# A change to a kernel

A Trainium2 kernel in raw Bass. Each change is traced through the code before it is run; then its result is given, and at the end why.

## The inputs

From the reference program:

~~~python
D_MODEL = 2048
BATCH = 1
SEQ = 256
DEPTH = 1
DEC_BATCH = 8
DEC_SEQ = 1
PAST_LEN = 2048
PAGE_SIZE = 128
MIX_WIDTH = D_MODEL
GLA_WIDTH = MIX_WIDTH // 2
RWKV_WIDTH = MIX_WIDTH - GLA_WIDTH
GLA_HEADS = 4
GLA_DV = GLA_WIDTH // GLA_HEADS
GLA_DK = GLA_DV // 2
GLA_KEY_WIDTH = GLA_HEADS * GLA_DK
GLA_GATE_RANK = 16
GLA_GATE_NORMALIZER = 16.0
GLA_CHUNK = 64
RWKV_HEAD = 64
RWKV_HEADS = RWKV_WIDTH // RWKV_HEAD
RWKV_W_RANK = 64
RWKV_A_RANK = 64
RWKV_G_RANK = 128
GLA_SPLITS = (GLA_KEY_WIDTH, GLA_KEY_WIDTH, GLA_WIDTH, GLA_GATE_RANK, GLA_WIDTH)
RWKV_SPLITS = (RWKV_WIDTH, RWKV_W_RANK, RWKV_WIDTH, RWKV_WIDTH, RWKV_A_RANK, RWKV_G_RANK)
GLA_COLS = sum(GLA_SPLITS)
RWKV_COLS = sum(RWKV_SPLITS)
IN_COLS = GLA_COLS + RWKV_COLS
N_GROUPS = 4
EXPERTS_PER_GROUP = 8
TOP_K_IN_GROUP = 2
EXPERT_FF = 512
NORM_EPS = 1e-6
GLA_NORM_EPS = 1e-5
RWKV_GN_EPS = 64e-5
kernel_name = 'hymba_gla_rwkv7_hmoe_adaln'
~~~

The reference program's inputs, by name, type and shape:

~~~text
x_prompt: float32 [1, 256, 2048]
x_sample: float32 [8, 1, 2048]
state_gla: float32 [1, 8, 4, 128, 256]
state_rwkv: float32 [1, 8, 16, 64, 64]
state_shift: float32 [1, 8, 3328]
c_prompt: float32 [1, 2048]
c_sample: float32 [8, 2048]
w_ada: float32 [1, 2048, 12288]
b_ada: float32 [1, 12288]
norm_mix: float32 [1, 2048]
norm_ffn: float32 [1, 2048]
w_in: float32 [1, 2048, 6416]
gla_gate_w2: float32 [1, 16, 512]
gla_gate_b: float32 [1, 512]
gla_norm: float32 [1, 256]
rwkv_mu: float32 [1, 3328]
rwkv_w0: float32 [1, 1024]
rwkv_w2: float32 [1, 64, 1024]
rwkv_a0: float32 [1, 1024]
rwkv_a2: float32 [1, 64, 1024]
rwkv_g2: float32 [1, 128, 1024]
rwkv_k_k: float32 [1, 1024]
rwkv_k_a: float32 [1, 1024]
rwkv_r_k: float32 [1, 16, 64]
rwkv_gn_w: float32 [1, 1024]
rwkv_gn_b: float32 [1, 1024]
w_out: float32 [1, 2048, 2048]
w_router_group: float32 [1, 2048, 4]
w_router_expert: float32 [1, 2048, 32]
w_exp_gate: float32 [1, 4, 8, 2048, 512]
w_exp_up: float32 [1, 4, 8, 2048, 512]
w_exp_down: float32 [1, 4, 8, 512, 2048]
norm_final: float32 [2048]
w_ada_final: float32 [2048, 4096]
b_ada_final: float32 [4096]
~~~

## The kernel

This version passes the check below. Parts that the changes do not touch are left out, as marked.

~~~python
from contextlib import ExitStack
import numpy as np
import concourse.bass as bass
from concourse import mybir
F32 = mybir.dt.float32
F32R = mybir.dt.float32r
I32 = mybir.dt.int32
ALU = mybir.AluOpType
ACT = mybir.ActivationFunctionType
AX = mybir.AxisListType
P = 128
D = 2048
KD = D // P
NP_ = 256
NS = 8
NT = NP_ + NS
TC = NP_ // P
COND = 1 + NS
CPAD = 32
BANK = 512
# ... lines 21 to 28 left out
NG, NE, FF = 4, 8, 512
NEXP = NG * NE
SLOT = 64
CAP = SLOT - NS
PASSES = -(-NP_ // CAP)
RING = 4096
MIX_SLOTS, MOE_SLOTS = 4, 6
STEPS = 6
NPAIRS = NEXP // 2
# ... lines 38 to 44 left out
M_SH1, M_SC1, M_GT1, M_SH2, M_SC2, M_GT2, M_SHF, M_SCF = range(8)
def hymba_layer(nc, x_prompt, x_sample, state_gla, state_rwkv, state_shift, c_prompt, c_sample,
# ... lines 47 to 52 left out
    with ctx:
        sems = {}
        def S(name):
            if name not in sems:
                sems[name] = ctx.enter_context(nc.semaphore(name))
            return sems[name]
# ... lines 59 to 71 left out
        def once(name):
            for sem, steps in ONCE.items():
                if name in steps.split():
                    return S(sem), steps.split().index(name) + 1
            raise KeyError(name)
        def sb(name, cols, rows=P, dt=F32):
            return ctx.enter_context(nc.sbuf_tensor(name, [rows, cols], dt))
        sizes = (("ring", (MOE_SLOTS - 1) * RING + KD * NT), ("ht", KD * NT), ("g2", 1024), ("pj", NTILE * NT))
        with ExitStack() as parts:
            ring_r, ht_r, g2_r, pj_r = (parts.enter_context(nc.sbuf_tensor(f"{name}_parts", [P, cols], F32R))
                                  for name, cols in sizes)
        ring, ht_flat, g2, pj_flat = (sb(name, cols) for name, cols in sizes)
        ta = ring[:, MIX_SLOTS * RING:MOE_SLOTS * RING]
        tb = ring[:, 2 * RING:MIX_SLOTS * RING]
        xt_flat = sb("xt", KD * NT)
        xt = xt_flat[:].rearrange("p (k n) -> p k n", n=NT)
        ht = ht_flat[:].rearrange("p (k n) -> p k n", n=NT)
        pj = pj_flat[:].rearrange("p (k n) -> p k n", n=NT)
        mod = sb("mod", 8 * KD * COND)[:].rearrange("p (s k n) -> p s k n", s=8, n=COND)
        vecs = sb("vecs", V_END)
        ident = sb("ident", P)
# ... lines 93 to 111 left out
        pb = [ctx.enter_context(nc.psum_tensor(f"pb{i}", [P, BANK], F32)) for i in range(8)]
# ... lines 113 to 185 left out
        at = [0]
        def room(cols):
            at[0] += cols
            return pj_flat[:, at[0] - cols:at[0]]
        lg_t = room(NT)[0:NG + NEXP]
        lg = room(3 * 36).rearrange("p (c n) -> p c n", n=36)
        comb = room(3 * 34).rearrange("p (c e) -> p c e", e=NEXP + 2)
        slots = room(TC * 34).rearrange("p (c e) -> p c e", e=NEXP + 2)
        wide = room(3 * NEXP).rearrange("p (c g e) -> p c g e", g=NG, e=NE)
        pick, le, oh_1, oh_2 = (room(3 * NE).rearrange("p (c e) -> p c e", e=NE) for _ in range(4))
        g_exp, oh_g = (room(3 * NG).rearrange("p (c g) -> p c g", g=NG) for _ in range(2))
        top_g, top_1, top_2, least, e2, w_1, w_2 = (room(3) for _ in range(7))
        most_f, most = room(1), room(1).bitcast(I32)
        h_tok = room(TC * D).rearrange("p (c k r) -> p c k r", c=TC, r=P)
# ... lines 200 to 217 stand in the diff
        own_w = comb[:, TC, :]
        eight = misc[:, 384:392]
        acc_s = misc[:, 392:520].rearrange("p (k n) -> p k n", n=NS)
        ms_tok = misc[:, 520:523]
        root_in = misc[:, 523:524]
        ms_all, rs_own = misc[:, 520:532], misc[:, 524:532]
        sh_rows, shs_rows = ht_flat[:, 0:D], ht_flat[:, D:D + P]
# ... lines 225 to 232 left out
        def slot(s):
            return ring[:, s * RING:(s + 1) * RING]
# ... lines 235 to 243 left out
        IN_DEST = [*range(24), TWA, TG7, *range(TK7, TK7 + 8), *range(TR, TR + 8), *range(TV7, TV7 + 8)]
# ... lines 245 to 260 left out
        block = ctx.enter_context(nc.Block())
# ... lines 262 to 264 left out
            def __call__(self, ins):
                self.n += 1
                ins.then_inc(self.sem, 1)
                self.eng.wait_ge(self.sem, self.n)
# ... lines 269 to 279 stand in the diff
        GS_BANKS = (2, 3, 4, 5)
        X_BANKS = (4, 5)
        EARLY = 2 * KD
        EARLY_AT = (TR * NT, TV7 * NT, TK7 * NT)
        EARLY_PER_TILE = (0, 1, 2, 1, 2, 1, 2, 1, 2, 2, 2, 1, 2, 2, 1, 2, 2, 1, 2, 2, 1)
        GROUPS = [slice(c * CH, (c + 1) * CH) for c in range(NCH)] + [slice(NP_, NT)]
# ... lines 286 to 292 left out
        def y_end(b):
            if b < 8:
                cols = slice((b // 2) * BANK, (b // 2 + 1) * BANK)
                return y_tok[:, b % 2, cols], sh_rows[:, cols], b % 2
            return ys_all, shs_rows, TC
        def own(x):
            return x.rearrange("p k (q s) -> p k q s", q=2)[:, :, :, NS:SLOT]
        PIECES = 8
        R2_SLOTS = (1, 2, 0)
        OUT_SLOTS = (0, 1, 2, 3)
        LEVELS = 8
        @block.sync
        def _(sp):
            def ada_load(sec):
                src = ada_src(sec)
                for i in range(8):
                    rnd, s = 2 * sec + i // 4, i % 4
                    if rnd > 0:
                        sp.wait_ge(S("ring_free"), MIX_SLOTS * (rnd - 1) + s + 1)
# ... lines 312 to 326 left out
            def in_unit(u):
# ... lines 328 to 331 left out
                else:
                    first, col = ((13, 1088), (17, 0), (21, 2112))[(u - 13) // 4]
# ... lines 334 to 351 left out
            def ada_load2(weights, sec, at, peeled=0, pieces=range(PIECES)):
                for i in pieces:
# ... lines 354 to 359 left out
                    src = weights[:, bass.ds(at * D, D)].rearrange("(k p) c -> p k c", p=P)
# ... lines 361 to 364 left out
            for tile, part, col, width in SHIFT_PARTS:
                at = tile * P + part
                sp.dma_start(ss_prompt[0, :, col:col + width], shift_out[0:1, at:at + width]).then_inc(S("ss_out"), 16)
# ... lines 368 to 373 left out
            def out_load(i):
                s = out_slot(i)
                if i >= 4:
                    sp.wait_ge(S("out_ps"), 2 * (i - 4) + 2)
# ... lines 378 to 383 left out
                sp.dma_start(slot(s).rearrange("p (k c) -> p k c", c=256),
                             w_out[0, :, i * 256:(i + 1) * 256].rearrange("(k p) c -> p k c", p=P))\
                    .then_inc(S(f"ring_full{s}"), 16)
            for i in range(8):
                out_load(i)
# ... lines 389 to 410 stand in the diff
                expert_load(0, step, step - 2)
            with sp.Fori(1, NPAIRS) as i:
                for step in range(STEPS):
                    expert_load(i, step, i * STEPS + (step - 2))
            sp.wait_ge(*once("cap_ready"))
            count = sp.value_load(most[0:1, 0:1], min_val=0, max_val=NP_)
            with sp.If(count > CAP):
                with sp.Fori(1, PASSES) as ps:
# ... lines 419 to 421 left out
            for b in (0, 1, 2, 3, 4, 5, 6, 7):
                if b in END_DVE:
                    sp.wait_ge(S("yo_d"), END_DVE.index(b) + 1)
                else:
                    sp.wait_ge(S("yo_p"), END_ACT.index(b) + 1)
                cols = slice((b // 2) * BANK, (b // 2 + 1) * BANK)
                sp.dma_start(y_prompt[0, (b % 2) * P:(b % 2 + 1) * P, cols], y_tok[:, b % 2, cols]).then_inc(S("y_out"), 16)
# ... lines 429 to 433 left out
        def _(pool):
# ... lines 435 to 452 left out
            for tile, part, col, width in SHIFT_PARTS:
                at = tile * P + part
                pool.dma_start(shift_row[:, at:at + width], state_shift[0, :, col:col + width])\
                    .then_inc(S("shift_in"), 16)
            pool.dma_start(gl_w, w_in[0, :, D:D + GATE_RANK].rearrange("(k p) c -> p k c", p=P)).then_inc(S("shift_in"), 16)
# ... lines 458 to 503 left out
            for first, last in ((0, 7), (7, 14), (14, 16)):
                at = (pj_flat[:, TWA * NT:TWA * NT + 252], pj_flat[:, TGL * NT:TGL * NT + 252], rstd[:, 0:72])[first // 7]
                at = at.rearrange("p (k c) -> p k c", c=NG + NEXP)
# ... lines 507 to 525 left out
            STEPS = 20
# ... lines 527 to 600 left out
        def _(act):
# ... lines 602 to 612 left out
            for g, group in enumerate(rows):
                at = 0
# ... lines 615 to 649 left out
            def upper(q):
                for k in range(4 * q, 4 * q + 4):
                    act.activation(ht[:, k, 0:NP_], ht[:, k, 0:NP_], ACT.Identity, bias=mod[:, M_SH1, k, 0:1],
                                   scale=gscale[:, k, 0:1]).then_inc(S("h_act"), 1)
# ... lines 654 to 661 left out
            def evac(t):
                act.wait_ge(S("in_ps"), t + 1)
                src, d = pb[t % 2][:, 0:NT], IN_DEST[t]
# ... lines 665 to 789 left out
            def rate_out(first, n):
                for i in range(first, first + n):
                    t = i % 8
                    act.wait_ge(S("rs_ps"), i + 1)
                    dst, at = ((t0, V_W0), (rb, V_A0))[i // 8]
# ... lines 795 to 877 left out
            for c in range(NCH):
# ... lines 879 to 906 left out
                for hf in range(2):
                    act.wait_ge(S("ck_sa"), c * 2 + (hf + 1))
                    act.copy(sa[:, 4 * hf:4 * hf + 4, :], eight(P_BANKS[hf])[:, 0:4, :]).then_inc(S("ck_sae"), 1)
                act.wait_ge(S("ck_y"), c * 2 + 2)
                act.copy(y8[:, :, c * CH:(c + 1) * CH], eight(3)).then_inc(S("ck_yev"), 1)
            act.wait_ge(*once("sr_ps"))
            act.copy(sr_new, eight(0)).then_inc(once("sr_evac")[0], 1)
            def out_weight_hi(t):
                s, m = out_slot(t // 2), t % 2
                act.wait_ge(S(f"ring_full{s}"), out_loads(t // 2))
                if t >= 2:
                    act.wait_ge(S("out_ps"), t - 1)
                act.copy(w_hi[:, m], weight_tile(ring, s, m)).then_inc(S("w_hi"), 1)
            def x_out(k):
                act.wait_ge(S("xT_ps"), KD + k + 1)
                act.copy(xt[:, k, 0:NP_], pb[X_BANKS[k % 2]][:, 0:NP_]).then_inc(S("xT_evac"), 1)
# ... lines 923 to 935 left out
            def mid_parts(k):
# ... lines 937 to 940 left out
                act.activation(sq_mid[k % 2], xt[:, k, :], ACT.Square).then_inc(S("sq_mid"), 1)
# ... lines 942 to 963 left out
            act.copy(lg_t, pb[6][0:NG + NEXP, 0:NT]).then_inc(once("lg_evac")[0], 1)
            mid_out(KD - 1)
            def tokens_out(c):
                act.wait_ge(*once("rs_mid"))
                act.wait_ge(S("h2t_evac"), KD)
                act.activation(h_tok[:, c], h_tok[:, c], ACT.Identity, scale=ms_tok[:, c:c + 1]).then_inc(S("h_norm"), 1)
# ... lines 970 to 975 left out
            def sh_out(b):
                act.wait_ge(S("sh_ps"), b + 1)
                if b < 4:
                    act.copy(sh_rows[:, b * BANK:(b + 1) * BANK], pb[3 + b % 4][:]).then_inc(S("sh_evac"), 1)
                else:
# ... lines 981 to 1021 stand in the diff
                with act.Fori(1, PASSES) as ps:
                    moe_act(ps)
            act.activation(root_in, root_in, ACT.Sqrt)
            for k in range(KD):
                act.wait_ge(S("m_done"), k + 1)
                act.activation(sq_end[:, k, 0:NP_], xt[:, k, 0:NP_], ACT.Square).then_inc(S("sq_end"), 1)
                act.activation(u_end[:, k, 0:NP_], xt[:, k, 0:NP_], ACT.Identity, scale=gscale[:, k, 0:1])\
                    .then_inc(S("u_act"), 1)
            act.wait_ge(*once("x2_s"))
            act.activation(sq_end[:, :, NP_:NT], xt[:, :, NP_:NT], ACT.Square).then_inc(once("sq_s")[0], 1)
# ... lines 1032 to 1043 left out
        def _(dve):
# ... lines 1045 to 1066 left out
            def rms_start(n):
                dve.wait_ge(S("ms_ps"), n)
                dve.tensor_scalar(rstd, pb[0][:, 0:NT], 1.0 / D, EPS, ALU.mult, ALU.add).then_inc(S("ms_sum"), 1)
# ... lines 1070 to 1082 left out
            def ada(sec):
                n = sec
                dve.wait_ge(S("ada_tr"), n + 1)
                src = pb[6][:].rearrange("p (j g r) -> p g j r", j=4, g=4)[:, :, :, 0:COND]
# ... lines 1087 to 1116 left out
            def evac(t):
                src, d = pb[t % 2], IN_DEST[t]
# ... lines 1119 to 1185 left out
            def level_select(l):
                dve.wait_ge(S("lv_ps"), l + 1)
                src = [pb[2 + 2 * (l % 2) + i][:].rearrange("p (h n) -> p h n", n=P) for i in range(2)]
# ... lines 1189 to 1252 left out
            for a in range(2):
                first = CPAD - NS + 4 * a
# ... lines 1255 to 1488 left out
            for i in range(2):
                ks = slice(8 + 4 * i, 12 + 4 * i)
                dve.wait_ge(S("o_hi"), i + 2)
                dve.tensor_tensor(ht_lo[:, ks, :], ht[:, ks, :], ht_hi[:, ks, :].bitcast(F32), ALU.subtract)\
                    .then_inc(S("out_lo"), 1)
            dve.wait_ge(S("consts"), N_CONSTS + N_MASKS + 1 + N_STATE + 5)
# ... lines 1495 to 1503 stand in the diff
                dve.tensor_tensor(weight_tile(ring_r, s, m), weight_tile(ring, s, m), w_hi[:, m].bitcast(F32),
                                  ALU.subtract).then_inc(S("w_lo_d"), 1)
            for t in range(KD):
                dve.wait_ge(S("out_ps"), t + 1)
                dve.wait_ge(S("xT_evac"), KD + t + 1)
                b = pb[t % 4]
                dve.scalar_tensor_tensor(out=xt[:, t, 0:NP_], in0=b[:, 0:NP_], scalar=mod[:, M_GT1, t, 0:1],
                                         in1=xt[:, t, 0:NP_], op0=ALU.mult, op1=ALU.add)
                dve.wait_ge(S("x1"), t)
                link(dve.tensor_tensor(tmp_s, b[:, NP_:NT], mod[:, M_GT1, t, 1:COND], ALU.mult))
                dve.tensor_tensor(xt[:, t, NP_:NT], xt[:, t, NP_:NT], tmp_s, ALU.add).then_inc(S("x1"), 1)
# ... lines 1515 to 1549 left out
            dve.tensor_tensor(e2, top_2, top_1, ALU.subtract).then_inc(once("rt_d2")[0], 1)
# ... lines 1551 to 1562 left out
            dve.tensor_tensor(wide, oh_1.unsqueeze(2).to_broadcast([P, 3, NG, NE]), by_g, ALU.mult).then_inc(once("routed")[0], 1)
# ... lines 1564 to 1573 left out
            dve.tensor_copy(most[:, 0:1], most_f).then_inc(once("cap_ready")[0], 1)
            link(dve.scalar_tensor_tensor(out=sl, in0=pb[1][:, 0:2 * NEXP].rearrange("p (c e) -> p c e", e=NEXP),
                                          scalar=float(NS + 1), in1=wide.rearrange("p c g e -> p c (g e)")[:, 0:TC],
                                          op0=ALU.add, op1=ALU.mult))
            link(dve.tensor_scalar(sl, sl, -1.0, None, ALU.add))
# ... lines 1579 to 1599 stand in the diff
                    dve.memset(own_w, 0.0).then_inc(S("m_next"), 1)
                    dve.wait_ge(S("m_next"), ps)
                    dve.wait_ge(S("m_ga"), ps * GA)
                moe_dispatch(ps * 17, 0)
                if isinstance(ps, int):
                    dve.tensor_copy(shs_in.rearrange("p (b k) -> p k b", k=KD), mod[:, M_SHF, :, 1:COND])\
# ... lines 1606 to 1635 stand in the diff
                with dve.Fori(1, PASSES) as ps:
                    moe_dve(ps)
            for k in range(KD):
                dve.wait_ge(S("m_last"), k + 1)
                out = pb[LAST_BANKS[k % 3]]
                dve.tensor_tensor(acc_s[:, k, :], acc_s[:, k, :], out[:, NP_:NT], ALU.add)
                dve.scalar_tensor_tensor(out=xt[:, k, 0:NP_], in0=out[:, 0:NP_], scalar=mod[:, M_GT2, k, 0:1],
                                         in1=xt[:, k, 0:NP_], op0=ALU.mult, op1=ALU.add).then_inc(S("m_done"), 1)
# ... lines 1644 to 1652 left out
            dve.tensor_tensor(xt[:, :, NP_:NT], xt[:, :, NP_:NT], acc_s, ALU.add).then_inc(once("x2_s")[0], 1)
# ... lines 1654 to 1667 left out
            dve.tensor_scalar(ms_tok[:, TC:3], pb[7][:, TC:3], 1.0 / D, EPS, ALU.mult, ALU.add).then_inc(once("rss_sum")[0], 1)
# ... lines 1669 to 1673 left out
            dve.wait_ge(S("sh_evac"), 5)
# ... lines 1675 to 1683 left out
        def _(pe):
# ... lines 1685 to 1729 left out
            def x_turn(q):
                for k in range(4 * q, 4 * q + 4):
                    if k >= 4:
                        pe.wait_ge(S("xT_evac"), k - 3)
                    bank = pb[2 + k % 4]
# ... lines 1735 to 1793 left out
            def level(l):
# ... lines 1795 to 1799 left out
                for i in range(1 if l == 0 else 2):
                    for h in range(GLA_H):
                        ks, qs = (0, 1) if l == 0 else (i, i)
# ... lines 1803 to 1834 left out
            def sample_out(j):
                h, a = j // 2, j % 2
                pe.wait_ge(S("gs_s"), j + 1)
                for g in range(4):
                    at = NP_ + 4 * a + g
# ... lines 1840 to 2264 left out
            def mid_turn(k):
# ... lines 2266 to 2269 left out
                pe.transpose(pb[7][0:NS, NP_:NP_ + P], u_mid[k % 2][:, NP_:NT], ident[:]).then_inc(S("h2t_ps"), 1)
# ... lines 2271 to 2280 left out
            for t in range(KD):
# ... lines 2282 to 2294 left out
                out_tile(t, 8 if t < 2 or t == KD - 1 else 0).then_inc(S("out_ps"), 1)
# ... lines 2296 to 2307 left out
            def sh_turn(b):
                if b >= 4:
                    pe.wait_ge(S("sh_evac"), b - 3)
                    last = pe.transpose(pb[3 + b % 4][:, 0:P], shs_in, ident[:])
                else:
                    for j in range(4):
                        last = pe.matmul(pb[3 + b % 4][:, j * P:(j + 1) * P],
                                         mod[:, M_SHF, 4 * b + j, 0:1].to_broadcast([P, P]), ident[:], start=True, stop=True)
                last.then_inc(S("sh_ps"), 1)
# ... lines 2317 to 2324 left out
            for b in range(2, 4):
                sh_turn(b)
            pe.wait_ge(*once("routed"))
            m = [wide[:, c].rearrange("p g e -> p (g e)") for c in range(TC)]
            pe.matmul(pb[1][:, 0:NEXP], mstrict[:], m[0], start=True, stop=True)
            pe.matmul(pb[1][:, NEXP:2 * NEXP], ones[:], m[0], start=True, stop=False)
            pe.matmul(pb[1][:, NEXP:2 * NEXP], mstrict[:], m[1], start=False, stop=True)
# ... lines 2332 to 2437 stand in the diff
                return last
            def last_quad(j):
                pe.wait_ge(S("sq_quad"), 3 * j + 3)
# ... lines 2441 to 2444 left out
            def last_turn(b):
# ... lines 2446 to 2450 left out
                if b >= 6:
                    before = b - 6
                    if before in END_DVE:
                        pe.wait_ge(S("yo_d"), END_DVE.index(before) + 1)
                    else:
                        pe.wait_ge(S("yo_a"), END_ACT.index(before) + 1)
                if c == TC:
                    last = pe.transpose(pb[END_BANKS[b % 6]][:, 0:P], us_all, ident[:])
                else:
                    for j in range(4):
                        last = pe.transpose(pb[END_BANKS[b % 6]][:, j * P:(j + 1) * P], u_end[:, 4 * q + j, c * P:(c + 1) * P], ident[:])
                last.then_inc(S("yo_ps"), 1)
            for k in range(KD):
                last_scatter(k)
# ... lines 2465 to 2471 stand in the diff
            last_quad(2)
            for k in range(12, KD):
                last = last_squares(k)
# ... lines 2475 to 2499 left out
    for name, shape in _OUTS:
# ... lines 2501 to 2505 left out
~~~

## The check

Each version is built for the chip and then run in the instruction-level simulator with its race detector on. The run must end, and the outputs must be finite and agree with the reference within bounds. A version can fail by a data race, a semaphore race, a deadlock, NaN or inf, wrong values, a read of memory that it has not written, or a refusal by the build. The simulator fills memory that was never written with NaN and refuses most reads of bytes that still belong to an earlier tile.

## Change 1, to the kernel above

~~~diff
--- before.py
+++ after.py
@@ -200,18 +200,19 @@
         xg = room(KD * P).rearrange("p (k s) -> p k s", s=P)
         sg_at = at[0]
         sg = room(FF)
-        sg_in_rows = sg.rearrange("p (r c) -> p c r", c=FF // P)
-        hid_t = room(FF).rearrange("p (c s) -> p c s", s=P)
-        disp = room(TC * P).rearrange("p (c s) -> p c s", c=TC)
-        w_slot = room(1)
-        y_hi, y_lo = (pj_r[:, at[0] + i * D:at[0] + (i + 1) * D] for i in range(2))
+        sg2 = sg.rearrange("p (e f) -> p e f", e=2)
+        sg_in_rows = sg.rearrange("p (e r c) -> p e c r", e=2, c=FF // P)
+        hid_t = room(FF).rearrange("p (e c s) -> p e c s", e=2, s=SLOT)
+        disp = room(TC * 2 * P).rearrange("p (c e a s) -> p c e a s", c=TC, e=2, a=2)
+        w_slot = room(2)
+        y_hi, y_lo = (pj_r[:, at[0] + i * D:at[0] + (i + 1) * D].rearrange("p (e n f) -> p e n f", e=2, n=2) for i in range(2))
         hs_tok = xg.rearrange("p k s -> p (k s)")[0:NS].rearrange("p (k r) -> p k r", r=P)
         mid_at = pj_flat[:, sg_at:sg_at + 5 * NT]
         u_mid = [mid_at[:, i * NT:(i + 1) * NT] for i in range(2)]
         sq_mid = [mid_at[:, (2 + i) * NT:(3 + i) * NT] for i in range(2)]
         sq_acc = mid_at[:, 4 * NT:5 * NT]
         assert at[0] + 2 * D <= NTILE * NT
-        pwt = g2_r[:, 0:NT]
+        pwt = g2_r[:, 0:2 * NT].rearrange("p (e n) -> p e n", e=2)
         h2s = misc[:, 0:KD * NS].rearrange("p (k n) -> p k n", n=NS)
         slot_no = misc[:, 128:256].rearrange("p (a s) -> p a s", a=2)
         own_slot = misc[0:NS, 256:384]
@@ -269,11 +270,19 @@
         def levels(flat, size):
             v = flat.rearrange("p (b n) -> p b n", n=size)
             return v, v[:, :, size // 2 - 1:size // 2].to_broadcast([P, GLA_H * NP_ // size, size])
-        GA, XG = 4 * NPAIRS + 2, 2 * NPAIRS + 1
+        GA, XG = 4 * NPAIRS + 4, 2 * NPAIRS + 2
         counts = {}
-        def moe_slot(step, q):
-            return (2, 0, 4)[step % 3] + q
+        STEP_GATE = (0, 2)
+        STEP_UP = (1, 4)
+        STEP_DOWN = (3, 5)
+        def wide_slot(step):
+            return ring[:, step % 3 * 2 * RING:(step % 3 + 1) * 2 * RING]
         GATHER_BANKS = (7, 0, 1, 7)
+        FIRST_BANKS = (7, 2, 4, 6)
+        SCATTER_GROUPS = [(8 * n + j, 8 * n + 4 + j, 8 * n + j + 1, 8 * n + 5 + j) for n in range(2) for j in (0, 2)]
+        def y_block(y, k, e):
+            r = slice(SLOT * (k // 4 % 2), SLOT * (k // 4 % 2) + SLOT)
+            return r, y[r, e, k // 8, k % 4 * P:(k % 4 + 1) * P]
         MS_BANKS = (4, 5, 0, 1)
         LAST_BANKS = (0, 1, 2)
         GO_BANKS = (3, 4, 5, 2)
@@ -389,22 +398,17 @@
             sp.wait_ge(*once("sr_ps"))
             sp.wait_ge(S("ck_s"), 2 * NCH)
             def expert_load(pair, step, freed=None):
-                for q in range(2):
-                    s = moe_slot(step, q)
-                    if freed is not None:
-                        sp.wait_ge(S("m_step"), freed)
-                    elif s < MIX_SLOTS:
-                        sp.wait_ge(S("out_ps"), 8 + 2 * OUT_SLOTS.index(s) + 2)
-                    else:
-                        sp.wait_ge(S("out_ps"), KD)
-                    half, w = step % 2, (w_exp_gate, w_exp_up, w_exp_down)[step // 2]
-                    src = w[0].rearrange("g e a b -> (g e) a b")[bass.ds(pair * 2 + q, 1)]
-                    if step < 4:
-                        src = src.rearrange("o (p k) f -> p (o k) f", p=P)[:, 8 * half:8 * half + 8, :]
-                    else:
-                        src = src.rearrange("o (p k) f -> p (o k) f", p=P)[:, 2 * half:2 * half + 2, :]
-                    sp.dma_start(slot(s).rearrange("p (k f) -> p k f", f=src.shape[2]), src)\
-                        .then_inc(S(f"m_full{s}"), 16)
+                if freed is not None:
+                    sp.wait_ge(S("m_step"), freed)
+                elif step == 0:
+                    sp.wait_ge(S("out_ps"), 12)
+                else:
+                    sp.wait_ge(S("out_ps"), KD)
+                w, e = [(w, e) for w, steps in ((w_exp_gate, STEP_GATE), (w_exp_up, STEP_UP), (w_exp_down, STEP_DOWN))
+                        for e, at in enumerate(steps) if at == step][0]
+                src = w[0].rearrange("g e a b -> (g e) a b")[bass.ds(pair * 2 + e, 1)].rearrange("o (p k) f -> p (o k) f", p=P)
+                sp.dma_start(wide_slot(step).rearrange("p (k f) -> p k f", f=src.shape[2]), src)\
+                    .then_inc(S(f"m_full{step % 3}"), 16)
             for step in range(3):
                 expert_load(0, step)
             for step in range(3, STEPS):
@@ -981,41 +985,52 @@
                     act.copy(shs_rows, pb[3 + b % 4][:, 0:P]).then_inc(S("sh_evac"), 1)
             for b in range(4):
                 sh_out(b)
-            def moe_gather_out(ga, b):
+            def moe_gather_out(ga, b, bank):
                 act.wait_ge(S("m_ga"), ga + (b + 1))
                 for j in range(4):
                     k = 4 * b + j
                     last = act.activation(own(xg[:, k:k + 1, :]),
-                                          own(pb[GATHER_BANKS[b]][:, j * P:(j + 1) * P].rearrange("p (k s) -> p k s", s=P)),
+                                          own(pb[bank][:, j * P:(j + 1) * P].rearrange("p (k s) -> p k s", s=P)),
                                           ACT.Identity, bias=shx[:, k, 0:1])
                 last.then_inc(S("m_xga"), 1)
+            def moe_pair(t, ga):
+                def gate_out(e):
+                    act.wait_ge(S("m_step"), t * STEPS + STEP_GATE[e] + 1)
+                    act.activation(sg2[:, e], pb[0][:, e * 256:(e + 1) * 256], ACT.Silu).then_inc(S("m_sg"), 1)
+                def hidden_out(e):
+                    act.wait_ge(S("m_hp"), t * 2 + e + 1)
+                    act.copy(hid_t[:, e], pb[6][:, e * 256:(e + 1) * 256].rearrange("p (c s) -> p c s", s=SLOT))\
+                        .then_inc(S("m_ht"), 1)
+                def down_out(e):
+                    for n in range(2):
+                        if n == 0:
+                            act.wait_ge(S("m_yb"), t * 2 + e + 1)
+                        else:
+                            act.wait_ge(S("m_step"), t * STEPS + STEP_DOWN[e] + 1)
+                        act.copy(y_hi[:, e, n, :], pb[2 + 2 * e + n][:]).then_inc(S("m_yh"), 1)
+                gate_out(0)
+                act.wait_ge(S("m_wt"), t + 1)
+                act.copy(pwt[:, :, 0:NP_], pb[7][:].rearrange("p (e n) -> p e n", e=2)).then_inc(S("m_wte"), 1)
+                hidden_out(0)
+                gate_out(1)
+                down_out(0)
+                moe_gather_out(ga + 4, 0, GATHER_BANKS[0])
+                hidden_out(1)
+                moe_gather_out(ga + 4, 2, GATHER_BANKS[2])
+                down_out(1)
             def moe_act(ps):
-                moe_gather_out(ps * GA, 0)
+                moe_gather_out(ps * GA, 0, FIRST_BANKS[0])
+                moe_gather_out(ps * GA, 2, FIRST_BANKS[2])
                 if isinstance(ps, int):
                     sh_out(4)
-                    act.activation(y_hi, xt[:, 0:8, 0:NP_], ACT.Copy, scale=0.0)
-                    for n in range(4):
-                        act.activation(y_lo[:, n * BANK:(n + 1) * BANK], xt[:, 0:2, 0:NP_], ACT.Copy, scale=0.0)\
-                            .then_inc(S("m_yl"), 1)
-                if isinstance(ps, int):
                     act.wait_ge(*once("cap_ready"))
                     counts["act"] = act.value_load(most[0:1, 0:1], min_val=0, max_val=NP_)
-                with act.Fori(0, NPAIRS) as i:
-                    t = ps * NPAIRS + i
-                    moe_gather_out(ps * GA + i * 4, 2)
-                    act.wait_ge(S("m_step"), t * STEPS + 2)
-                    act.activation(sg, pb[0][:], ACT.Silu).then_inc(S("m_sg"), 1)
-                    act.wait_ge(S("m_wt"), t + 1)
-                    act.copy(pwt[:, 0:NP_], pb[7][:, 0:NP_]).then_inc(S("m_wte"), 1)
-                    moe_gather_out(ps * GA + i * 4 + 4, 0)
-                    act.wait_ge(S("m_hp"), t + 1)
-                    act.copy(hid_t, pb[6][:].rearrange("p (c s) -> p c s", s=P)).then_inc(S("m_ht"), 1)
-                    for n in range(4):
-                        if n < 3:
-                            act.wait_ge(S("m_yb"), t * 3 + n + 1)
-                        else:
-                            act.wait_ge(S("m_step"), t * STEPS + 6)
-                        act.copy(y_hi[:, n * BANK:(n + 1) * BANK], pb[2 + n][:]).then_inc(S("m_yh"), 1)
+                    moe_pair(0, 0)
+                    with act.Fori(1, NPAIRS) as i:
+                        moe_pair(i, i * 4)
+                else:
+                    with act.Fori(0, NPAIRS) as i:
+                        moe_pair(ps * NPAIRS + i, ps * GA + i * 4)
             moe_act(0)
             count = counts["act"]
             with act.If(count > CAP):
@@ -1495,9 +1510,9 @@
             dve.memset(lg, 0.0)
             dve.memset(slots, -1.0)
             dve.memset(comb, 0.0)
-            for c in range(TC):
-                dve.tensor_scalar(pwt[:, c * P:(c + 1) * P], ident[:], 0.0, None, ALU.mult)
-            link(dve.tensor_tensor(pwt[:, NP_:NT], ident[:, 0:NS], ident[:, SLOT:SLOT + NS], ALU.add))
+            for e in range(2):
+                last = dve.tensor_tensor(pwt[:, e, NP_:NT], ident[:, 0:NS], ident[:, SLOT:SLOT + NS], ALU.add)
+            link(last)
             def out_weight_lo(t):
                 dve.wait_ge(S("w_hi"), IN_TILES + t + 1)
                 s, m = out_slot(t // 2), t % 2
@@ -1579,21 +1594,46 @@
             def moe_dispatch(n, t):
                 for q in range(2):
                     for c in range(TC):
-                        last = dve.tensor_scalar(disp[:, c, q * SLOT:(q + 1) * SLOT], slot_no[:, 0, :],
+                        last = dve.tensor_scalar(disp[:, c, q], slot_no,
                                                  slots[:, c, bass.ds(t * 2 + q, 1)], None, ALU.is_equal)
                 last.then_inc(S("m_dp"), 1)
-            def moe_gather_out(ga, b):
+            def moe_gather_out(ga, b, bank):
                 dve.wait_ge(S("m_ga"), ga + (b + 1))
-                dve.tensor_tensor(own(xg[:, 4 * b:4 * b + 4, :]), own(pb[GATHER_BANKS[b]][:].rearrange("p (k s) -> p k s", s=P)),
+                dve.tensor_tensor(own(xg[:, 4 * b:4 * b + 4, :]), own(pb[bank][:].rearrange("p (k s) -> p k s", s=P)),
                                   shx[:, 4 * b:4 * b + 4, 0:1].unsqueeze(3).to_broadcast([P, 4, 2, CAP]), ALU.add)\
                     .then_inc(S("m_xgd"), 1)
             def moe_add(t):
-                for k in range(KD):
-                    dve.wait_ge(S("m_sc"), t * KD + (k + 1))
-                    out = pb[2 + k % 4]
-                    dve.tensor_tensor(acc_s[:, k, :], acc_s[:, k, :], out[:, NP_:NT], ALU.add)
-                    dve.scalar_tensor_tensor(out=xt[:, k, 0:NP_], in0=out[:, 0:NP_], scalar=mod[:, M_GT2, k, 0:1],
-                                             in1=xt[:, k, 0:NP_], op0=ALU.mult, op1=ALU.add).then_inc(S("m_add"), 1)
+                for g, ks in enumerate(SCATTER_GROUPS):
+                    for i, k in enumerate(ks):
+                        dve.wait_ge(S("m_sc"), (t - 1) * NE + (2 * g + i // 2 + 1))
+                        out = pb[2 + i]
+                        dve.tensor_tensor(acc_s[:, k, :], acc_s[:, k, :], out[:, NP_:NT], ALU.add)
+                        dve.scalar_tensor_tensor(out=xt[:, k, 0:NP_], in0=out[:, 0:NP_], scalar=mod[:, M_GT2, k, 0:1],
+                                                 in1=xt[:, k, 0:NP_], op0=ALU.mult, op1=ALU.add).then_inc(S("m_add"), 1)
+            def moe_pair(t, i, n, ga, first=False):
+                def hidden(e):
+                    dve.wait_ge(S("m_sg"), t * 2 + e + 1)
+                    dve.wait_ge(S("m_step"), t * STEPS + STEP_UP[e] + 1)
+                    dve.scalar_tensor_tensor(out=sg2[:, e], in0=sg2[:, e], scalar=w_slot[:, e:e + 1],
+                                             in1=pb[1][:, e * 256:(e + 1) * 256], op0=ALU.mult, op1=ALU.mult)\
+                        .then_inc(S("m_hid"), 1)
+                def down_lo(e):
+                    for b in range(2):
+                        dve.wait_ge(S("m_yh"), t * 4 + 2 * e + b + 1)
+                        dve.tensor_tensor(y_lo[:, e, b, :], pb[2 + 2 * e + b][:], y_hi[:, e, b, :].bitcast(F32), ALU.subtract)\
+                            .then_inc(S("m_yl"), 1)
+                if not first:
+                    moe_add(t)
+                dve.wait_ge(S("m_wt"), t + 1)
+                dve.tensor_copy(w_slot, pb[6][:, 0:2]).then_inc(S("m_ws"), 1)
+                moe_dispatch(n + 1, i + 1)
+                dve.wait_ge(S("m_ws"), t + 1)
+                hidden(0)
+                down_lo(0)
+                hidden(1)
+                moe_gather_out(ga + 4, 1, GATHER_BANKS[1])
+                moe_gather_out(ga + 4, 3, GATHER_BANKS[3])
+                down_lo(1)
             def moe_dve(ps):
                 if not isinstance(ps, int):
                     dve.tensor_scalar(sl, sl, -float(CAP), None, ALU.add)
@@ -1606,30 +1646,16 @@
                         .then_inc(once("shs_in_ready")[0], 1)
                     dve.scalar_tensor_tensor(out=gscale[:, :, :], in0=mod[:, M_SCF], scalar=1.0, in1=vec(V_NFIN, KD, COND),
                                              op0=ALU.add, op1=ALU.mult)
-                moe_gather_out(ps * GA, 1)
+                moe_gather_out(ps * GA, 1, FIRST_BANKS[1])
+                moe_gather_out(ps * GA, 3, FIRST_BANKS[3])
                 if isinstance(ps, int):
                     counts["dve"] = dve.value_load(most[0:1, 0:1], min_val=0, max_val=NP_)
-                with dve.Fori(0, NPAIRS) as i:
-                    t = ps * NPAIRS + i
-                    moe_gather_out(ps * GA + i * 4, 3)
-                    moe_add(t)
-                    dve.wait_ge(S("m_wt"), t + 1)
-                    for q in range(2):
-                        r = slice(SLOT * q, SLOT * q + SLOT)
-                        last = dve.tensor_copy(w_slot[r, :], pb[6][r, q:q + 1])
-                    last.then_inc(S("m_ws"), 1)
-                    moe_dispatch(ps * 17 + i + 1, i + 1)
-                    dve.wait_ge(S("m_ws"), t + 1)
-                    dve.wait_ge(S("m_sg"), t + 1)
-                    dve.wait_ge(S("m_step"), t * STEPS + 4)
-                    dve.scalar_tensor_tensor(out=sg, in0=sg, scalar=w_slot, in1=pb[1][:], op0=ALU.mult, op1=ALU.mult)\
-                        .then_inc(S("m_hid"), 1)
-                    moe_gather_out(ps * GA + i * 4 + 4, 1)
-                    for n in range(4):
-                        dve.wait_ge(S("m_yh"), t * 4 + n + 1)
-                        cols = slice(n * BANK, (n + 1) * BANK)
-                        dve.tensor_tensor(y_lo[:, cols], pb[2 + n][:], y_hi[:, cols].bitcast(F32), ALU.subtract)\
-                            .then_inc(S("m_yl"), 1)
+                    moe_pair(0, 0, 0, 0, first=True)
+                    with dve.Fori(1, NPAIRS) as i:
+                        moe_pair(i, i, i, i * 4)
+                else:
+                    with dve.Fori(0, NPAIRS) as i:
+                        moe_pair(ps * NPAIRS + i, i, ps * 17 + i, ps * GA + i * 4)
             moe_dve(0)
             count = counts["dve"]
             with dve.If(count > CAP):
@@ -2332,106 +2358,164 @@
             pe.matmul(pb[1][:, 2 * NEXP:3 * NEXP], ones[:], m[0], start=True, stop=False)
             pe.matmul(pb[1][:, 2 * NEXP:3 * NEXP], ones[:], m[1], start=False, stop=True).then_inc(once("rk_ps")[0], 1)
             pe.wait_ge(*once("cap_ready"))
-            def moe_gather(b):
-                bank = pb[GATHER_BANKS[b]]
+            def moe_gather(b, bank):
                 for j in range(4):
                     for c in range(TC):
-                        last = pe.matmul(bank[:, j * P:(j + 1) * P], h_tok[:, c, 4 * b + j, :], disp[:, c, :],
+                        last = pe.matmul(pb[bank][:, j * P:(j + 1) * P], h_tok[:, c, 4 * b + j, :], disp[:, c, :, 0, :],
                                          start=(c == 0), stop=(c == TC - 1))
                 last.then_inc(S("m_ga"), 1)
-            def scatter_tile(k):
-                out = pb[2 + k % 4][:, 0:NT]
-                pe.matmul(out, y_lo[:, k * P:(k + 1) * P], pwt, start=True, stop=False)
-                return pe.matmul(out, y_hi[:, k * P:(k + 1) * P], pwt, start=False, stop=True)
-            def moe_scatter(t, ks):
-                for k in ks:
-                    if k >= 4:
-                        pe.wait_ge(S("m_add"), t * KD + (k - 3))
-                    scatter_tile(k).then_inc(S("m_sc"), 1)
-            def moe_step(t, step):
-                for q in range(2):
-                    s = moe_slot(step, q)
-                    pe.wait_ge(S(f"m_full{s}"), (t * 2 + step // 3 + 1) * 16)
-                if step < 4:
-                    w = [slot(moe_slot(step, q)).rearrange("p (k f) -> p k f", f=FF) for q in range(2)]
-                    for j in range(8):
-                        k = step % 2 * 8 + j
-                        for q in range(2):
-                            last = pe.matmul(pb[step // 2][SLOT * q:SLOT * q + SLOT, :], xg[:, k, SLOT * q:SLOT * q + SLOT],
-                                             w[q][:, j, :], start=(k == 0), stop=(k == KD - 1))
+            def moe_scatter(t, g):
+                ks = SCATTER_GROUPS[g]
+                for a in range(2):
+                    for n, (e, y) in enumerate([(e, y) for e in range(2) for y in (y_lo, y_hi)]):
+                        for i in (2 * a, 2 * a + 1):
+                            r, block = y_block(y, ks[i], e)
+                            last = pe.matmul(pb[2 + i][:, 0:NT], block, pwt[r, e, :], start=(n == 0), stop=(n == 3))
+                    last.then_inc(S("m_sc"), 1)
+            def moe_full(t, step):
+                pe.wait_ge(S(f"m_full{step % 3}"), (t * 2 + step // 3 + 1) * 16)
+            def moe_in(step, e, bank, k0, k1):
+                w = wide_slot(step).rearrange("p (k f) -> p k f", f=FF)
+                for k in range(k0, k1):
+                    for h in range(2):
+                        last = pe.matmul(pb[bank][SLOT * h:SLOT * h + SLOT, e * 256:(e + 1) * 256],
+                                         xg[:, k, SLOT * e:SLOT * e + SLOT], w[:, k, h * 256:(h + 1) * 256],
+                                         start=(k == 0), stop=(k == KD - 1))
+                if k1 == KD:
+                    last.then_inc(S("m_step"), 1)
+            def moe_down(step, e):
+                w = wide_slot(step).rearrange("p (k f) -> p k f", f=D)
+                for n in range(2):
+                    for c in range(4):
+                        for h in range(2):
+                            at = (2 * n + h) * BANK
+                            last = pe.matmul(pb[2 + 2 * e + n][SLOT * h:SLOT * h + SLOT, :], hid_t[:, e, c, :],
+                                             w[:, c, at:at + BANK], start=(c == 0), stop=(c == 3))
+                    last.then_inc(S("m_step" if n else "m_yb"), 1)
+            def moe_turn(e):
+                for c in range(4):
+                    for h in range(2):
+                        r = slice(SLOT * h, SLOT * h + SLOT)
+                        last = pe.matmul(pb[6][r, e * 256 + c * SLOT:e * 256 + (c + 1) * SLOT], sg_in_rows[r, e, c, :],
+                                         ident[r, r], start=True, stop=True)
+                last.then_inc(S("m_hp"), 1)
+            def moe_places(i):
+                for e in range(2):
+                    for c in range(TC):
+                        twice = disp[:, c, e].rearrange("p a s -> p (a s)")
+                        pe.matmul(pb[6][:, e:e + 1], twice, comb[:, c, bass.ds(i * 2 + e, 1)], start=(c == 0), stop=False)
+                    pe.matmul(pb[6][:, e:e + 1], own_slot, comb[0:NS, TC, bass.ds(i * 2 + e, 1)], start=False, stop=True)
+                for e in range(2):
+                    for c in range(TC):
+                        twice = disp[:, c, e].rearrange("p a s -> p (a s)")
+                        last = pe.transpose(pb[7][:, e * 256 + c * P:e * 256 + (c + 1) * P], twice, ident[:])
+                last.then_inc(S("m_wt"), 1)
+            def moe_pair(t, i, n, xg_out, first=False):
+                moe_full(t, 0)
+                pe.wait_ge(S("m_xga"), xg_out + 1)
+                if first:
+                    moe_gather(1, FIRST_BANKS[1])
+                    moe_in(0, 0, 0, 0, 4)
+                    pe.wait_ge(S("sh_evac"), 4)
+                    moe_gather(2, FIRST_BANKS[2])
+                    pe.wait_ge(S("m_xgd"), xg_out + 1)
+                    moe_in(0, 0, 0, 4, 8)
+                    moe_gather(3, FIRST_BANKS[3])
+                    pe.wait_ge(S("m_xga"), xg_out + 2)
+                    moe_in(0, 0, 0, 8, 12)
+                    pe.wait_ge(*once("shs_in_ready"))
+                    sh_turn(4)
+                    pe.wait_ge(S("m_xgd"), xg_out + 2)
+                    moe_in(0, 0, 0, 12, KD)
                 else:
-                    w = [slot(moe_slot(step, q)).rearrange("p (k f) -> p k f", f=D) for q in range(2)]
-                    for n in range(4):
-                        for j in range(2):
-                            c = (step - 4) * 2 + j
-                            for q in range(2):
-                                last = pe.matmul(pb[2 + n][SLOT * q:SLOT * q + SLOT, :], hid_t[:, c, SLOT * q:SLOT * q + SLOT],
-                                                 w[q][:, j, n * BANK:(n + 1) * BANK], start=(c == 0), stop=(c == 3))
-                        if step == 5 and n < 3:
-                            last.then_inc(S("m_yb"), 1)
-                last.then_inc(S("m_step"), 1)
+                    pe.wait_ge(S("m_xgd"), xg_out + 1)
+                    moe_in(0, 0, 0, 0, 7)
+                    pe.wait_ge(S("m_yl"), t * 4)
+                    moe_in(0, 0, 0, 7, 8)
+                    moe_scatter(t, 0)
+                    pe.wait_ge(S("m_xga"), xg_out + 2)
+                    pe.wait_ge(S("m_xgd"), xg_out + 2)
+                    moe_in(0, 0, 0, 8, KD - 1)
+                    pe.wait_ge(S("m_add"), (t - 1) * KD + 4)
+                    moe_in(0, 0, 0, KD - 1, KD)
+                    moe_scatter(t, 1)
+                moe_full(t, 1)
+                moe_in(1, 0, 1, 0, 5)
+                if not first:
+                    pe.wait_ge(S("m_add"), (t - 1) * KD + 8)
+                moe_in(1, 0, 1, 5, 6)
+                if not first:
+                    moe_scatter(t, 2)
+                moe_in(1, 0, 1, 6, 10)
+                if not first:
+                    pe.wait_ge(S("m_add"), (t - 1) * KD + 12)
+                moe_in(1, 0, 1, 10, 11)
+                if not first:
+                    moe_scatter(t, 3)
+                moe_places(i)
+                moe_in(1, 0, 1, 11, KD)
+                moe_full(t, 2)
+                pe.wait_ge(S("m_sg"), t * 2 + 1)
+                moe_in(2, 1, 0, 0, 7)
+                pe.wait_ge(S("m_hid"), t * 2 + 1)
+                moe_in(2, 1, 0, 7, 8)
+                moe_turn(0)
+                moe_in(2, 1, 0, 8, KD)
+                moe_full(t, 3)
+                pe.wait_ge(S("m_ht"), t * 2 + 1)
+                if first:
+                    pe.wait_ge(S("sh_evac"), 5)
+                else:
+                    pe.wait_ge(S("m_add"), (t - 1) * KD + KD)
+                moe_down(3, 0)
+                moe_full(t, 4)
+                moe_in(4, 1, 1, 0, KD)
+                pe.wait_ge(S("m_wte"), t + 1)
+                pe.wait_ge(S("m_dp"), n + 2)
+                moe_gather(0, GATHER_BANKS[0])
+                pe.wait_ge(S("m_sg"), t * 2 + 2)
+                pe.wait_ge(S("m_hid"), t * 2 + 2)
+                moe_gather(1, GATHER_BANKS[1])
+                moe_turn(1)
+                moe_gather(2, GATHER_BANKS[2])
+                pe.wait_ge(S("m_xga"), xg_out + 3)
+                moe_gather(3, GATHER_BANKS[3])
+                moe_full(t, 5)
+                pe.wait_ge(S("m_ht"), t * 2 + 2)
+                moe_down(5, 1)
             def moe_pe(ps):
                 pe.wait_ge(S("m_dp"), ps * 17 + 1)
-                if not isinstance(ps, int):
-                    pe.wait_ge(S("m_hid"), ps * NPAIRS)
+                if isinstance(ps, int):
+                    pe.wait_ge(S("h_norm"), TC)
+                    moe_gather(0, FIRST_BANKS[0])
+                    counts["pe"] = pe.value_load(most[0:1, 0:1], min_val=0, max_val=NP_)
+                    moe_pair(0, 0, 0, 0, first=True)
+                    with pe.Fori(1, NPAIRS) as i:
+                        moe_pair(i, i, i, i * 2)
+                else:
+                    pe.wait_ge(S("m_hid"), ps * NPAIRS * 2)
+                    pe.wait_ge(S("m_yl"), ps * NPAIRS * 4)
                     pe.wait_ge(S("m_xga"), ps * XG)
                     pe.wait_ge(S("m_xgd"), ps * XG)
-                else:
-                    pe.wait_ge(S("h_norm"), TC)
-                moe_gather(0)
-                moe_gather(1)
-                if isinstance(ps, int):
-                    pe.wait_ge(*once("shs_in_ready"))
-                    sh_turn(4)
-                if isinstance(ps, int):
-                    counts["pe"] = pe.value_load(most[0:1, 0:1], min_val=0, max_val=NP_)
-                with pe.Fori(0, NPAIRS) as i:
-                    t, n, xg_out = ps * NPAIRS + i, ps * 17 + i, ps * XG + i * 2
-                    pe.wait_ge(S("m_xga"), xg_out + 1)
-                    pe.wait_ge(S("m_xgd"), xg_out + 1)
-                    moe_step(t, 0)
-                    moe_gather(2)
-                    moe_gather(3)
-                    pe.wait_ge(S("m_yl"), t * 4 + 4)
-                    moe_scatter(t, range(0, 5))
-                    pe.wait_ge(S("m_xga"), xg_out + 2)
-                    pe.wait_ge(S("m_xgd"), xg_out + 2)
-                    moe_step(t, 1)
-                    moe_scatter(t, range(5, 10))
-                    moe_step(t, 2)
-                    moe_scatter(t, range(10, KD))
-                    for c in range(TC):
-                        pe.matmul(pb[6][:, 0:2], disp[:, c, :], comb[:, c, bass.ds(i * 2, 2)], start=(c == 0), stop=False)
-                    pe.matmul(pb[6][:, 0:2], own_slot, comb[0:NS, TC, bass.ds(i * 2, 2)], start=False, stop=True)
-                    for c in range(TC):
-                        last = pe.transpose(pb[7][:, c * P:(c + 1) * P], disp[:, c, :], ident[:])
-                    last.then_inc(S("m_wt"), 1)
-                    moe_step(t, 3)
-                    pe.wait_ge(S("m_wte"), t + 1)
-                    pe.wait_ge(S("m_dp"), n + 2)
-                    moe_gather(0)
-                    pe.wait_ge(S("m_hid"), t + 1)
-                    for c in range(4):
-                        last = pe.transpose(pb[6][:, c * P:(c + 1) * P], sg_in_rows[:, c, :], ident[:])
-                    last.then_inc(S("m_hp"), 1)
-                    moe_gather(1)
-                    pe.wait_ge(S("m_ht"), t + 1)
-                    pe.wait_ge(S("m_add"), t * KD + KD)
-                    moe_step(t, 4)
-                    moe_step(t, 5)
+                    for b in range(4):
+                        moe_gather(b, FIRST_BANKS[b])
+                    with pe.Fori(0, NPAIRS) as i:
+                        moe_pair(ps * NPAIRS + i, i, ps * 17 + i, ps * XG + i * 2)
             moe_pe(0)
             count = counts["pe"]
             with pe.If(count > CAP):
                 with pe.Fori(1, PASSES) as ps:
                     moe_pe(ps)
-                pe.wait_ge(S("m_yl"), PASSES * NPAIRS * 4 + 4)
+                pe.wait_ge(S("m_yl"), PASSES * NPAIRS * 4)
             def last_scatter(k):
-                pe.wait_ge(S("m_yl"), NPAIRS * 4 + k // 4 + 1)
+                pe.wait_ge(S("m_yl"), NPAIRS * 4 - 1 + k // 8)
                 if k >= 3:
                     pe.wait_ge(S("m_done"), k - 2)
                 out = pb[LAST_BANKS[k % 3]][:, 0:NT]
-                pe.matmul(out, y_lo[:, k * P:(k + 1) * P], pwt, start=True, stop=False)
-                pe.matmul(out, y_hi[:, k * P:(k + 1) * P], pwt, start=False, stop=True).then_inc(S("m_last"), 1)
+                for n, (e, y) in enumerate([(e, y) for e in range(2) for y in (y_lo, y_hi)]):
+                    r, block = y_block(y, k, e)
+                    last = pe.matmul(out, block, pwt[r, e, :], start=(n == 0), stop=(n == 3))
+                last.then_inc(S("m_last"), 1)
             def last_sums(x, start, stop):
                 for c in range(TC):
                     last = pe.matmul(pb[SUM_BANKS[c]][:, c:c + 1], x[:, c * P:(c + 1) * P], ones[:, 0:1], start=start, stop=stop)
@@ -2465,7 +2549,7 @@
                 if k in (8, 9):
                     last_turn(k - 8)
                 if k == 12:
-                    pe.wait_ge(S("m_yl"), NPAIRS * 4 + 2)
+                    pe.wait_ge(S("m_yl"), NPAIRS * 4)
                     last_turn(2)
                 if k in (7, 11):
                     last_quad(k // 4 - 1)
~~~

### Trace

1. The hunks, in order.
 - Layout: `disp` grows from 256 to 512 columns and `w_slot` to 2. `sg`, `hid_t`, `y_hi`, `y_lo` become per-expert views. `pwt` takes 528 columns of `g2_r`.
 - Constants: GA=68, XG=34, step tables, `wide_slot`, `FIRST_BANKS`, `SCATTER_GROUPS`, `y_block`.
 - SP: one 8192-column load per step, on `m_full{step % 3}`.
 - ACT: `moe_pair`, with the zeroing of `y_hi`/`y_lo` removed.
 - DVE: `pwt` start values, duplicated dispatch, regrouped `moe_add`, `moe_pair`, pass loop.
 - PE: gathers, scatters, projections, turns, `last_scatter`, and the last `m_yl` waits.

2. Space. The rooms sum to 781 through `most`, 4877 with `h_tok`, 6925 with `xg`, 7949 with `sg` and `hid_t`, and 8463 with `disp` and `w_slot`. Adding 2*D gives 12559 columns. `IN_DEST` names 50 tiles, so if they are distinct NTILE*NT is at least 13200 and the assert holds. `pwt` uses 528 of the 1024 columns of `g2`. Any other tenant of columns 264 to 527 is in lines left out.

3. Ring loads. Three wide slots end at column 24576 of 24704. Step 0 covers old slots 0 and 1, whose old waits were `out_ps` 10 and 12; the new wait is 12. The other first loads wait for KD. Step 3 of pair 0 waits `m_step` 1, which is the end of step 0 in the same slot. Step 0 of pair i waits 6i-2, the end of step 3 of pair i-1. PE waits `(t*2 + step//3 + 1)*16`: 16 and 32 for t=0, and 496 and 512 for t=15. A refill follows PE's wait on the previous fill, so no two DMAs share a count. This closes.

4. Does the new layout compute the same sums? Partition 64h+s of bank 0 holds slot s and FF column h*256+j. `moe_turn` uses j=4r+c and puts r on partition 64h+r, so the FF index is 4*(64h+r)+c. The down load splits `(p k)` with k=4, the same order. `moe_down` puts D block 2n+h into bank 2+2e+n at rows 64h. `y_block` takes rows by k//4%2 and block k//8, for example k=13: h=1, n=1, columns 128 to 255 of that block. That is column 3*512+128 = 13*128, which is correct.

5. Weights per row. `twice` flattens both copies of the slot mask, so `w_slot[:, e]` and `pwt[:, e]` have the same values in each half, provided both rows of `slot_no` hold the same numbers. Its writer is left out; its `a=2` shape is not new. `own_slot` spans 128 columns. The sample columns come from `ident[:, 0:NS]` plus `ident[:, SLOT:SLOT+NS]`, identity in both halves, which serves each expert.

6. Is anything read before being written, with the zeroing gone? Pair 0 skips both `moe_scatter` and `moe_add`. Pair 1 waits `m_yl` 4, after all four blocks of both y buffers are written. `pwt[:, :, 0:NP_]` is copied whole in pair 0, and PE waits `m_wte` 1. That closes it.

7. First-trip banks. Gathers go to banks 7, 2, 4, 6. `sh_turn` 0 to 3 used banks 3 to 6. PE waits `sh_evac` 4 before gathers 2 and 3. Bank 2 has earlier readers; `m_dp` 1 follows DVE's earlier work and `h_norm` 2 follows ACT's, and the Trainium skill describes both queues as strict FIFO. `sh_turn(4)` takes bank 3, and `moe_down(3, 0)` waits `sh_evac` 5. Banks 2, 4 and 6 are released by `m_xgd` and `m_xga` before reuse.

8. Gather counts. Four initial increments and four per pair make 68 per pass. Pair t waits 4t+4+b+1; for t=15 that is 65 to 68. `m_xga` and `m_xgd` reach 34 each. Each `moe_in` range waits for its block: in pair 0, `m_xga` 1, `m_xgd` 1, `m_xga` 2, `m_xgd` 2; later pairs wait xg_out+1 and +2 on both. New gathers follow `moe_in(4, 1, ...)`, the last reader of `xg`.

9. Banks 0, 1, 6, 7 in a middle pair, t=5. Gate 1 enters bank 0 after `m_sg` 11; gather 1 reuses it after `m_sg` 12. Up 1 enters bank 1 after `m_hid` 11; gather 2 after 12. `moe_turn(0)` follows `m_hid` 11, hence DVE's read of `w_slot` from bank 6. `moe_turn(1)` follows `m_ht` 11, and the next places follow `m_ht` 12. Bank 7: gather 0 after `m_wte` 6, gather 3 after `m_xga` 13, next transposes after `m_xgd`. `disp` is rewritten after `m_wt` 6, after all its readers.

10. Accumulation flags. In bank 0 the two halves lie in different quadrants, so each `start` clears its own. Expert 1 starts once expert 0's sums are complete, so cleared bits lose no data. Matmuls interleaved into an open group go to other banks.

11. Can different row tiles collide? In a scatter, banks 2 and 4 take only rows 0 to 63, and banks 3 and 5 only rows 64 to 127. `moe_turn` sends both row halves into bank 6, but to partitions 0 to 63 and 64 to 127. The Trainium skill's PSUM page measures the row-tile collision within one bank and quadrant; AWS's wording there is wider, by bank. The outputs share no quadrant, so a small doubt remains.

12. Scatter and add. Each pair after pair 0 gives `m_sc` 8 increments, matching NE=8. Pair 1 waits 1 to 8; pair 15 waits 113 to 120. The groups are 0,4,1,5; 2,6,3,7; and the same plus 8: all sixteen blocks once. PE waits `m_add` 4, 8, 12 past the base before reusing banks 2 to 5, and 16 before `moe_down(3, 0)`.

13. Can a cycle arise? PE needs `m_sg` 1, then `m_hid` 1, while ACT and DVE need only steps 0 and 1 and the places. ACT's `hidden_out(0)` follows `m_hp`, and PE then waits `m_ht`. ACT's gather 0 follows `down_out(0)`, whose steps precede PE's wait on `m_xga`. DVE's `down_lo(0)` needs `m_yh`, before `hidden(1)`. No wait looks forward.

14. Ending. `last_scatter` waits 63 for k below 8: e=1, n=0 is the 63rd block. It waits 64 afterwards. Banks 0 and 1 are released earlier on the same DVE and ACT chains. In a second pass, `m_dp` 18, `m_hid` 32, `m_yl` 64 and the XG counts match the increments.

15. No fault follows from the printed lines. The riskiest new accesses are the first-trip gathers into banks 2, 4 and 6, closed by `sh_evac` 4 and by `m_dp` with `h_norm`. What remains is the hidden tenancy of `g2` and the row halves in bank 6. The forecast is a pass.

Verdict before the run: it passes the check (chance of passing: 77 in 100).

### Result

The version passed the check.

## Why change 1 passed

A near version failed with a data race:

~~~text
PsumBankConflict: PSUM bank conflict (core 0): PE WRITE(pb0) and the earlier Activation READ(pb0) both use PSUM bank 0, partitions 0-31, and nothing orders them: the earlier instruction is Activation instruction #476 and engine PE is only synchronized with Activation instructions through #474.
Prior Instruction I-1979 : ACT Activation wait:S[m_step]>=1 out=[dt.float32@pj_set+6925:[[13464, 128], [1, 256]]] in=[dt.float32@pb0_set:[[512, 128], [1, 256]], 0, 1, 0] func=ActivationFunctionType.Silu  update:S[m_sg]++1
[cut]
~~~

From that version to this one (the hunks that bear on the fault; 3 others are left out):

~~~diff
--- before.py
+++ after.py
@@ -2450,6 +2456,8 @@
                 moe_in(1, 0, 1, 11, KD)
                 moe_full(t, 2)
-                moe_in(2, 1, 0, 0, 8)
+                pe.wait_ge(S("m_sg"), t * 2 + 1)
+                moe_in(2, 1, 0, 0, 7)
                 pe.wait_ge(S("m_hid"), t * 2 + 1)
+                moe_in(2, 1, 0, 7, 8)
                 moe_turn(0)
                 moe_in(2, 1, 0, 8, KD)
~~~

The easiest place to break was PSUM bank 0 between the two experts' gate products. In `gate_out(0)`, ACT reads `pb[0][:, 0:256]` for the Silu. PE then starts expert 1's gate with `moe_in(2, 1, 0, 0, 7)`, which writes columns 256 to 511 of the same bank across partitions 0 to 127. The columns are disjoint, but the bank and quadrants are the same.

The message counts that as a conflict. The Trainium skill's PSUM page states the same rule: two engines must be kept apart by bank × quadrant, not by address.

`pe.wait_ge(S("m_sg"), t * 2 + 1)` before that call keeps it right, because the Silu itself increments `m_sg`.

The near version went from `moe_full(t, 2)` straight into `moe_in(2, 1, 0, 0, 8)`. Its wait on `m_hid` came only after those eight k blocks. That wait does imply the Silu, since `hidden(0)` waits for `m_sg`, but it came too late for them.

The message's ACT instruction waits `m_step` ≥ 1, writes from column 6925 (the start of `sg`) and updates `m_sg`, so it is pair 0's `gate_out(0)`. The PE instruction is cut; it is likely the first matmul of `moe_in(2, 1, 0, 0, 8)`. The simulator pass does not settle chip behaviour; a chip run is not run.

The trace in hindsight. The forecast was right. Step 9 decided it: "Gate 1 enters bank 0 after `m_sg` 11" is correct for t=5, and the same line gives 1 for pair 0, the pair in the near version's message. Step 15 named the first-trip gathers as the riskiest access instead; the near run points to bank 0.

Step 15's "No fault follows from the printed lines" is false for a pass after the first, and step 7's release of bank 4 holds only in pass 0. In a later pass gather 2 goes to bank 4 through `FIRST_BANKS`, and the pair that follows runs `moe_scatter(t, 0)`, which writes banks 2 to 5, before `pe.wait_ge(S("m_xga"), xg_out + 2)`, so nothing printed orders ACT's read of bank 4 before that write. Step 14 matched only the counts of that pass; the check's pass does not show that it was run.

Step 2 (other tenants of `g2`), step 5 (the writer of `slot_no`) and step 7 (earlier readers of bank 2) rested partly on left-out lines; the pass shows no checker fault there. It also settles step 11's row-half doubt for the checker only; on a chip that is not run.

To carry over. When two products are packed into column halves of one PSUM bank, on the same quadrants, and another engine reads the first half without waiting for the second product, check that the second product's first matmul, not a later one, comes after a wait that covers the other engine's read of the first half.
